# A change to a kernel

A Trainium2 kernel in raw Bass. Each change is traced through the code before it is run; then its result is given, and at the end why.

## The inputs

From the reference program:

~~~python
D_MODEL = 1024
BATCH = 1
SEQ = 256
DEPTH = 2
CHUNK = 64
Q_BLOCK = 128
NORM_EPS = 1e-6
N_MIXERS = 2
N_GDN_LAYERS = (DEPTH + 1) // 2
N_MLA_LAYERS = DEPTH // 2
GDN_K_HEADS = D_MODEL // 128
GDN_V_HEADS = 2 * GDN_K_HEADS
GDN_HEAD_K = 128
GDN_HEAD_V = 128
GDN_CONV = 4
GDN_KEY_DIM = GDN_K_HEADS * GDN_HEAD_K
GDN_VAL_DIM = GDN_V_HEADS * GDN_HEAD_V
GDN_CONV_DIM = 2 * GDN_KEY_DIM + GDN_VAL_DIM
GDN_IN_DIM = GDN_CONV_DIM + GDN_VAL_DIM + 2 * GDN_V_HEADS
MLA_HEADS = D_MODEL // 128
MLA_Q_RANK = 3 * D_MODEL // 8
MLA_KV_RANK = D_MODEL // 4
MLA_NOPE = 128
MLA_ROPE = 64
MLA_V = 128
MLA_IN_DIM = MLA_Q_RANK + MLA_KV_RANK + MLA_ROPE
ROPE_BASE = 10000.0
D_FF = -(-8 * D_MODEL // (3 * 256)) * 256
HEAD_DIM = 64
ROPE_THETA = 10000.0
BLOCK = 128
NEG_INF = -1e30
DA_HEADS = D_MODEL // (2 * HEAD_DIM)
DA_QK = DA_HEADS * 2 * HEAD_DIM
DA_V = DA_HEADS * 2 * HEAD_DIM
WINDOW = 128
SW_HEADS = D_MODEL // HEAD_DIM
SW_KV_HEADS = 4
SW_GROUP = SW_HEADS // SW_KV_HEADS
def setup_inputs(seed=0):
    out = dict(first_inputs(seed))
    for name, value in second_inputs(seed + 1).items():
        if name != "x":
            out[name + "_2"] = value
    return out
def setup_inputs(seed=0):
    import zlib
    import numpy as np
    out = dict(_drawn_inputs(seed))
    spreads = {}
    factors = {'gdn_out_norm': 2.866,
     'mla_q_norm': 8.0,
     'mla_kv_norm': 6.503,
     'ffn_norm_2': 3.323,
     'da_q_norm_2': 5.159,
     'da_k_norm_2': 5.117,
     'da_subln_2': 3.762,
     'kv_norm_2': 8.0,
     'k_norm_2': 8.0,
     'sw_q_norm_2': 8.0,
     'sw_sinks_2': 24.132}
    for name, (base, spread) in spreads.items():
        noise = np.random.default_rng([zlib.crc32(name.encode()), seed]).standard_normal(out[name].shape)
        drawn = base * np.exp(spread * noise) if base else spread * noise
        out[name] = __import__('jax').numpy.asarray(drawn.astype(out[name].dtype))
    for name, factor in factors.items():
        out[name] = (out[name] * factor).astype(out[name].dtype)
    return out
~~~

## The kernel

This version passes the check below. Parts that the changes do not touch are left out, as marked.

~~~python
from contextlib import ExitStack
import math
import concourse.bass as bass
from concourse import mybir
F32 = mybir.dt.float32
F32R = mybir.dt.float32r
I32 = mybir.dt.int32
BF16 = mybir.dt.bfloat16
ALU = mybir.AluOpType
ACT = mybir.ActivationFunctionType
AX_X = mybir.AxisListType.X
P = 128
SEQ = 256
T = SEQ // P
D = 1024
# ... lines 16 to 18 left out
HALF = 512
CHUNK = 64
EPS = 1e-6
# ... lines 22 to 26 left out
GH = 4
# ... lines 28 to 35 left out
HD = 64
DA_HEADS, SW_HEADS, SW_KV = 8, 16, 4
LAMBDA_INIT = 0.8 - 0.6 * math.exp(-0.3 * 0)
RING = 4
SPLIT = 6
# ... lines 41 to 64 left out
class Signals:
    def __init__(self, sem):
# ... lines 67 to 106 left out
        self.sums = sem("sums")
# ... lines 108 to 175 left out
        self.da_copied = sem("da_copied")
        self.qk_scaled = sem("qk_scaled")
        self.qk_roped = sem("qk_roped")
        self.out_sq = sem("out_sq")
        self.lam_sums = sem("lam_sums")
        self.lam_ready = sem("lam_ready")
        self.da_normed = sem("da_normed")
# ... lines 183 to 201 left out
class Rounds:
    def __init__(self, sem, name, rounds, scale, masks, dv, by=None):
# ... lines 204 to 210 left out
        self.end = sem(f"{name}_end")
class Chain:
# ... lines 213 to 218 left out
    def wait(self):
        self.eng.wait_ge(self.sem, self.turn + self.n)
# ... lines 221 to 223 left out
    def end(self, times):
# ... lines 225 to 227 left out
def program(nc, a, out):
    with ExitStack() as ctx:
# ... lines 230 to 235 left out
        B = [psum[:, i * HALF:(i + 1) * HALF] for i in range(8)]
# ... lines 237 to 244 left out
        work = sb("work", 11648)
# ... lines 246 to 258 left out
        def view(region, at, *shape):
            n = 1
            for d in shape:
                n *= d
            flat = region[:, at:at + n]
            names = "abcd"[:len(shape)]
            if len(shape) == 1:
                return flat
            return flat.rearrange(f"p ({' '.join(names)}) -> p {' '.join(names)}",
                                  **{c: d for c, d in zip(names[1:], shape[1:])})
# ... lines 269 to 298 left out
        def gate_and_up(w, r, c):
            halves = w.rearrange("(k p) (m n) -> p k m n", p=P, m=2)
            return 2, HALF, halves[:, 2 * r:2 * r + 2, :, c * 256:(c + 1) * 256]
# ... lines 302 to 314 left out
        for g in range(-1, GROUPS):
# ... lines 316 to 318 left out
            if g >= 0:
                z_piece[g] = add(quarters(a["gdn_w_in"], [(QKV + g * HALF, HALF)]))
# ... lines 321 to 328 left out
        a_da = add(quarters(a["da_w_qkv"], of_width(6, HALF)))
        a_dout = add_projection(a["da_w_o"], 8)
        ffns.append(add_ffn(2, a["w_gate_up_2"][0], a["w_down_2"][0]))
        a_kv = add(quarters(a["w_kv"], of_width(1, HALF)))
        a_swq = add(quarters(a["sw_w_q"], of_width(2, HALF)))
# ... lines 334 to 338 left out
        sg = view(work, 0, 2, T, 256)
        xg = view(work, 1024, T, 2, HALF)
        xy = view(work, 3072, T, D)
        junk, junk_y = view(work, 5120, D), view(work, 6144, D)
# ... lines 343 to 348 left out
        def take(*shape):
# ... lines 350 to 352 left out
            v = view(work, w_at[0], *shape)
# ... lines 354 to 362 left out
        og_junk = view(work, w_at[0] - 2 * GH * GD, T, GH, GD)
        kq_junk = view(work, w_at[0], 2, T * GA, GD)
# ... lines 365 to 390 left out
        l_squares = view(work, 2048, T, QR + KVR)
        l_qrT = view(work, 7936, LH // 2, SEQ)
        lss, lat_rs = cell(2 * T), cell(2 * T)
        at_o = view(work, 0, T, D)
        at_oT = view(parts, 0, 2, 8, SEQ)
        at_s = view(work, 5632, 2, 2, 3 * P)
        at_pT = view(work, 7168, 2, 3 * P)
        at_maps = view(work, 4096, T, 2, P)
        nmax, esum, erecs = ([cell(4).rearrange("p (t j) -> p t j", t=T) for _ in range(2)] for _ in range(3))
        esink = [cell(4).rearrange("p (t j) -> p t j", t=T) for _ in range(4)]
        scratch = view(work, 6400, 4096)
        qk_sq = view(work, 6400, 2, T, HALF)
        rot = view(work, 8448, 4, T, HALF // 2)
        d_qk = view(arena, 0, T, 2048)
        d_v = view(arena, 4096, T, DA_HEADS, 129)
# ... lines 406 to 413 left out
        sw_squares = view(work, 2048, 3, T, HALF)
        q_by = cell(T * 16).rearrange("p (t n) -> p t n", t=T)
        hss = cell(64)
        out_rs = cell(2 * 4 * T).rearrange("p (b n) -> p b n", b=2)
# ... lines 418 to 421 left out
        rotary = view(work, 11264, 3, 2 * T, 32)
# ... lines 423 to 474 left out
        def split_high(act, n):
            if n >= len(pieces):
                return
            act.wait_ge(w_ready[n % RING], landings(n))
            if n >= SPLIT:
                act.wait_ge(s.piece_used, n - SPLIT + 1)
            if n in WEIGHT_GAINS:
                for q, row in enumerate(WEIGHT_GAINS[n]):
                    half = slice(q * HALF, (q + 1) * HALF)
                    last = nc.scalar.activation(piece_slot(w_high, n)[:, half], piece_slot(ring, n)[:, half], ACT.Copy,
                                                scale=gains[:, row:row + 1])
                last.then_inc(s.w_hi, 1)
                return
            nc.scalar.activation(piece_slot(w_high, n), piece_slot(ring, n), ACT.Copy).then_inc(s.w_hi, 1)
        def split_low(dve, n):
            if n >= len(pieces):
                return
            dve.wait_ge(s.w_hi, n + 1)
            if n in WEIGHT_GAINS:
                for q, row in enumerate(WEIGHT_GAINS[n]):
                    half = slice(q * HALF, (q + 1) * HALF)
                    last = nc.vector.scalar_tensor_tensor(piece_slot(w_low, n)[:, half], piece_slot(ring, n)[:, half], gains[:, row:row + 1],
                                                          piece_slot(w_high, n)[:, half].bitcast(F32), ALU.mult, ALU.subtract)
                last.then_inc(s.w_lo, 1)
                return
            nc.vector.tensor_tensor(piece_slot(w_low, n), piece_slot(ring, n), piece_slot(w_high, n).bitcast(F32),
                                    ALU.subtract).then_inc(s.w_lo, 1)
# ... lines 502 to 512 left out
        def transposed(eng, call):
            end = call.base + len(call.fills) - 1
            emptied(eng, end)
            if end:
                emptied(eng, end - 1)
# ... lines 518 to 525 left out
        def fill_banks(pe, call, ready=None):
            for n in range(len(call.fills)):
                if ready:
                    ready(n)
                fill_bank(pe, call, n)
        def empty_bank(eng, call, n, odd):
            outs = call.fills[n][1]
            g = call.base + n
            bank = B[call.banks[n % len(call.banks)]]
            if call.splits >= 0:
                if odd:
                    eng.wait_ge(s.tp_psum, g + 1)
                    for dst, col, n_cols, by in outs:
# ... lines 539 to 541 left out
                else:
                    eng.wait_ge(s.hi, call.splits + n + 1)
                    for dst, col, n_cols, by in outs:
# ... lines 545 to 552 left out
            for dst, col, n_cols, by in outs:
# ... lines 554 to 562 left out
        def pair_fills(source, dst, tiles, by=None):
            fills = []
            for f in range(0, tiles, 2):
# ... lines 566 to 568 left out
                fills.append((ins, [(to, 0, HALF, by)]))
            return fills
        def norm_fills(k):
            name, row = NORM_GAINS[k]
            fills = []
            for b in range(KC // 2):
                ins = [(hn[:, t, (2 * b + q) * P:(2 * b + q + 1) * P], q * SEQ + t * P) for q in range(2) for t in range(T)]
                outs = [(hT[:, :, 2 * b + q, :], q * SEQ, SEQ, gain(name, row + 2 * b + q)) for q in range(2)]
                fills.append((ins, outs))
# ... lines 578 to 580 left out
        tp_lo = add_transposes(pair_fills(lambda t, f: at_o[:, t, f * P:(f + 1) * P], at_oT, 8), [0, 1, 2, 3])
        tp_dq = add_transposes(pair_fills(lambda t, f: d_qk[:, t, f * P:(f + 1) * P], d_qT, 8)
                               + pair_fills(lambda t, f: d_qk[:, t, D + f * P:D + (f + 1) * P], d_kT, 8), [4, 5, 6, 7])
        tp_do = add_transposes(pair_fills(lambda t, f: at_o[:, t, f * P:(f + 1) * P], at_oT, 8, gain("da_subln_2", 0)), [0, 1, 2, 3])
        tp_sq = add_transposes(pair_fills(lambda t, f: w_k2[:, t, f, :, :].rearrange("p a n -> p (a n)"), w_kT, SW_KV)
                               + pair_fills(lambda t, f: w_q[:, t, f * P:(f + 1) * P], w_qT, 8), [4, 5, 6, 7, 0, 1])
        tp_so = add_transposes(pair_fills(lambda t, f: at_o[:, t, f * P:(f + 1) * P], at_oT, 8), [0, 1, 2, 3])
        lat_rounds = Rounds(sem, "la", LH // 2, (NOPE + ROPE) ** -0.5, (None, shade_mla), 128)
        da_rounds = Rounds(sem, "da", DA_HEADS, HD ** -0.5, (None, shade_causal), 128)
        sw_rounds = Rounds(sem, "sw", SW_HEADS // 2, HD ** -0.5, (shade_window, shade_causal), HD, q_by)
        def score_banks(u):
            return psum[:, 2 * u * HALF:(2 * u + 2) * HALF].rearrange("p (j n) -> p j n", j=2)
        def outputs_of(A):
            wide = A.dv + 1
            both_t = psum[:, 6 * HALF:8 * HALF].rearrange("p (t n) -> p t n", t=T)[:, :, 0:2 * wide]
            both_t = both_t.rearrange("p t (j n) -> p t j n", j=2)
            return both_t[:, :, :, 0:A.dv], both_t[:, :, :, A.dv]
# ... lines 598 to 603 left out
        da_chunks = [d_qk[:, :, c * HALF:(c + 1) * HALF] for c in range(4)]
        spare = consts[:, CONST["mask_sw"][0] + 2 * P:CONST["mask_sw"][0] + 3 * P]
        sw_tables = [[tile_.rearrange("p (t n) -> p t n", t=T) for tile_ in tiles_] for tiles_ in (
            [work[:, 11264 + 64 * q:11328 + 64 * q] for q in range(4)],
            [work[:, 11520 + 64 * q:11584 + 64 * q] for q in range(2)] + [spare[:, 64 * q:64 * q + 64] for q in range(2)])]
        def rotate_gained(own, tt, src, dst, tables, steps=(0, 1, 2), read=None):
            n = src.shape[2]
            (x1, x2), (o1, o2) = halves_of(src), halves_of(dst)
            m = [rot[:, q, 0:src.shape[1], 0:n * 32].rearrange("p t (g n) -> p t g n", n=32) for q in range(4)]
            for step in steps[:]:
                if step < 2:
                    for q in (2 * step, 2 * step + 1):
                        own(tt(m[q], (x1, x2, x2, x1)[q], tables[q].unsqueeze(2).to_broadcast([P, src.shape[1], n, 32]), ALU.mult))
                else:
                    own.wait()
                    if read:
# ... lines 620 to 626 stand in the diff
            return hss[:, c * 16:c * 16 + T * n].rearrange("p (t g) -> p t g", t=T)
        def rotate_maps(own, tt, at, side):
            x1, x2 = (at.rearrange("p t (h m two n) -> p t h m two n", m=2, two=2, n=32)[:, :, :, :, e, :] for e in range(2))
            m = [rot[:, q, :, :].rearrange("p t (h m n) -> p t h m n", m=2, n=32) for q in range(4)]
            for q, xx in enumerate((x1, x2, x2, x1)):
                for t in range(T):
                    table = da_tables[:, side, q, t, :, :].unsqueeze(1).to_broadcast([P, 4, 2, 32])
# ... lines 634 to 646 left out
        def rotate_chunk(own, tt, src, dst, pairs=halves_of, table=1):
# ... lines 648 to 674 left out
        def _(pe):
# ... lines 676 to 701 left out
            def by_tokens(n0, cols, acc, free=None, src=hT, k=None, per=2, before=None, half=None):
# ... lines 703 to 719 left out
                for t in range(T):
# ... lines 721 to 724 left out
                    for r in range(KC // per):
# ... lines 726 to 730 left out
                        elif r == 0 and not half:
# ... lines 732 to 735 left out
            def turned(v):
                return lambda b, n, t: v[:, b, n, t * P:(t + 1) * P]
            def projection(pr, src, k=None, ready=None, second=None):
                def part(n, t):
                    w = landed(pe, pr.first + n)
                    for h in range(2):
                        last = mm3(B[4 + 2 * t + h][:, :], [src(b, n, t) for b in range(2)],
                                   [w[b][:, 0, h * HALF:(h + 1) * HALF] for b in range(2)], n == 0, n == pr.nk - 1)
                    return last
                for n in range(pr.pieces - TAIL):
                    if ready:
                        ready(n)
                    part(n, 0)
                    if n == 0 and second:
                        second()
                    part(n, 1).then_inc(s.piece_used, 1)
                for t in range(T):
                    for n in range(pr.pieces - TAIL, pr.pieces):
                        if ready and t == 0:
                            ready(n)
# ... lines 756 to 760 left out
                    if t == 0:
                        last.then_inc(s.sums, 1)
# ... lines 763 to 859 left out
            def beside_level(g, lv):
# ... lines 861 to 867 left out
                elif lv == 2 and more:
# ... lines 869 to 871 left out
                elif lv == 3 and more:
                    tile(at + 4)
                    tile(at + 5)
                elif lv == 4:
# ... lines 876 to 879 left out
                elif lv == 5 and more:
# ... lines 881 to 928 left out
            def ffn(F, k, after=None):
# ... lines 930 to 945 left out
                for t in range(T):
                    turned_in(k, t)
                    for r in range(4):
# ... lines 949 to 951 left out
                        elif r == 0:
# ... lines 953 to 962 left out
                                last.then_inc(s.ffn_mm, 1)
                        last.then_inc(s.piece_used, 1)
                        if r == 1:
                            turn_hidden(c - 1)
                def hidden_in(n):
                    if n == 2:
                        turn_hidden(GU - 1)
# ... lines 970 to 976 stand in the diff
                        for n in range(len(q(i, 0, t))):
                            for j in range(2):
                                mm(B[2 * u + j][:, keys_of(t)], q(i, j, t)[n], k(i, j, t)[n], start=(n == 0), stop=False)
                        for j in range(2):
                            tiles_ = [(kt, A.masks[1 if kt == t else 0]) for kt in range(t + 1)]
                            tiles_ = [(kt, shade) for kt, shade in tiles_ if shade is not None]
                            for n, (kt, shade) in enumerate(tiles_):
                                last = mm(B[2 * u + j][:, (t + kt) * P:(t + kt + 1) * P], ident_b, shade, start=False,
                                          stop=(n == len(tiles_) - 1))
                    last.then_inc(A.scores, 1)
                def turned_maps(i):
                    for j in range(2):
                        pe.wait_ge(A.exps, i * 2 + j + 1)
                        for n in range(3):
                            last = nc.tensor.transpose(B[4 + j][:, n * P:(n + 1) * P], at_s[:, i % 2, j, n * P:(n + 1) * P], ident)
                        last.then_inc(A.pT_psum, 1)
                def values(i):
                    wide = A.dv + 1
                    if i:
                        pe.wait_ge(A.end, i)
                    for j in range(2):
                        pe.wait_ge(A.pT, i * 2 + j + 1)
                        for t in range(T):
                            for kt in range(t + 1):
                                last = mm(B[6 + t][:, j * wide:(j + 1) * wide], at_pT[:, j, (t + kt) * P:(t + kt + 1) * P],
                                          v(i, j, kt), start=(kt == 0), stop=(kt == t))
                    last.then_inc(A.o_psum, 1)
                def turned_out(n):
                    if first_in:
                        first_in(n)
                    else:
# ... lines 1008 to 1013 stand in the diff
                for i in range(A.rounds):
                    turned_maps(i)
                    if beside and beside(i):
                        values(i)
                        again()
                        scores(i + 2)
                        continue
                    if i + 2 < A.rounds:
                        scores(i + 2)
                    elif outs and i == A.rounds - 1:
# ... lines 1024 to 1026 left out
                if not outs:
                    return None
                def outputs_in(n):
                    for m, at in late:
                        if n == at:
                            turned_out(m)
                    if n % 2 == 0:
                        emptied(pe, outs.base + n // 2)
                return outputs_in
            def all_written(A):
                return lambda: pe.wait_ge(A.end, A.rounds)
            pe.wait_ge(s.ident_loaded, 16)
            pe.wait_ge(s.rows_loaded, 16 * 2)
            nc.tensor.transpose(B[0][:, 0:N_GAINS], work[0:N_GAINS, 0:P], ident[0:N_GAINS, 0:N_GAINS]).then_inc(s.table_psum, 1)
            nc.tensor.transpose(B[1][:, 0:P], work[:, P:2 * P], ident).then_inc(s.table_psum, 1)
# ... lines 1042 to 1150 left out
            lat_in = attention(lat_rounds,
# ... lines 1152 to 1154 left out
            projection(a_lout, turned(at_oT), 3, lat_in, all_written(lat_rounds))
            ffn(ffns[1], 3, 5)
            def turned_in_time(c):
                def before(r):
# ... lines 1159 to 1161 left out
                    if n < 4:
                        pe.wait_ge(s.da_copied, 6 + n)
                    pe.wait_ge(s.qk_roped, n // 2 + 1)
                    fill_bank(pe, tp_dq, n)
                    fill_bank(pe, tp_dq, n + 1)
                return before
            by_tokens(a_da, HALF, lambda t: B[t], k=5)
            for c in range(1, 6):
                by_tokens(a_da + 4 * c, HALF, lambda t: B[(2 * c + t) % 8],
                          lambda t: c >= 4 and pe.wait_ge(s.da_copied, 2 * c + t - 7), before=turned_in_time(c))
            emptied(pe, tp_dq.base + 4)
# ... lines 1173 to 1184 stand in the diff
                if r == 3:
                    pe.wait_ge(s.sw_roped, 1)
                    fill_bank(pe, tp_sq, 0)
                    fill_bank(pe, tp_sq, 1)
            def queries_turned(t, r):
                if (t, r) == (1, 2):
                    pe.wait_ge(s.q_roped, 1)
                    fill_bank(pe, tp_sq, 2)
                    fill_bank(pe, tp_sq, 3)
            by_tokens(a_kv, HALF, lambda t: B[t], k=7)
            by_tokens(a_swq, HALF, lambda t: B[2 + t], before=keys_turned)
            by_tokens(a_swq + 4, HALF, lambda t: B[t], lambda t: pe.wait_ge(s.sw_copied, t + 1), before=queries_turned, half=s.q_half)
# ... lines 1197 to 1210 left out
            outputs_in = attention(sw_rounds,
                                   lambda i, j, t: (w_qT[64 * j:64 * j + 64, i, t * P:(t + 1) * P],),
                                   lambda i, j, t: (w_kT[64 * j:64 * j + 64, i // 2, 0:(t + 1) * P],),
                                   lambda i, j, kt: w_v[:, kt, i // 2, :], tp_so, beside=later_queries, again=more_scores)
            projection(a_sout, turned(at_oT), 8, outputs_in, all_written(sw_rounds))
            ffn(ffns[3], 8)
        @block.scalar
        def _(act):
            f = nc.scalar.activation
            own = Chain(act, s.act_step)
            def norm0():
                f(warm[:, 0:1], seed[:, 8:9], ACT.Sqrt)
                for t in range(T):
                    act.wait_ge(s.x_loaded, 16)
                    f(hn[:, t, :], x[:, t, :], ACT.Square, accum_out=ssq[:, t:t + 1]).then_inc(s.sq_done, 1)
# ... lines 1226 to 1228 left out
                    cols = D if t == 0 else HALF
# ... lines 1230 to 1239 left out
            def square_sums(k, t):
# ... lines 1241 to 1243 left out
                last = f(junk, x[:, t, :], ACT.Square, accum_out=ssq[:, t:t + 1])
                if k == 5:
                    last = f(junk_y, xy[:, t, :], ACT.Square, accum_out=ssq_y[:, t:t + 1])
# ... lines 1247 to 1249 left out
            def projection(pr, k, done=0):
                end = pr.first + pr.pieces
                for n in range(pr.first + done, end - 3):
                    split_high(act, n + SPLIT)
                if k:
                    turned_high(k, 0)
                split_high(act, end - 3 + SPLIT)
                if k:
                    square_sums(k, 0)
                split_high(act, end - 2 + SPLIT)
                split_high(act, end - 1 + SPLIT)
# ... lines 1261 to 1263 left out
            def ffn(F, k, after=None):
# ... lines 1265 to 1277 left out
                for c in range(GU + 1):
# ... lines 1279 to 1283 left out
                    split_high(act, first + SPLIT)
                    split_high(act, first + 1 + SPLIT)
                    if c:
                        high(c - 1)
                    if c < GU:
                        split_high(act, first + 2 + SPLIT)
                        split_high(act, first + 3 + SPLIT)
                projection(F.down, after, 2)
            def attention(A, sink=False, beside=None):
                for i in range(A.rounds):
                    u = i % 2
                    act.wait_ge(A.max, i + 1)
                    if sink:
                        f(esink[i % 4], esink[i % 4], ACT.Exp)
                    for j in range(2):
                        for t in range(T):
                            scale = A.scale if A.by is None else A.by[:, t, 2 * i + j:2 * i + j + 1]
                            last = f(at_s[:, u, j, keys_of(t)], B[2 * u + j][:, keys_of(t)], ACT.Exp, scale=scale,
                                     bias=nmax[u][:, t, j:j + 1])
                        last.then_inc(A.exps, 1)
                    for j in range(2):
                        act.wait_ge(A.pT_psum, i * 2 + j + 1)
                        f(at_pT[:, j, :], B[4 + j][:, 0:3 * P], ACT.Copy).then_inc(A.pT, 1)
                    if beside:
                        beside(i)
            act.dma_start(consts[:, 0:P], a["consts"][:, 0:P]).then_inc(s.ident_loaded, 16)
            act.dma_start(work[0:N_GAINS, 0:P], a["gain_rows"]).then_inc(s.rows_loaded, 16)
            act.dma_start(work[:, P:2 * P], a["gdn_conv_w"].rearrange("k (t n) -> (k t) n", n=P)).then_inc(s.rows_loaded, 16)
            for n in range(SPLIT):
                split_high(act, n)
# ... lines 1314 to 1331 left out
            def tiles(*which):
                for i in which:
                    tap(i)
                for i in which:
                    split_high(act, tile_piece[i] + SPLIT)
# ... lines 1337 to 1340 left out
            def squares_kq(g):
# ... lines 1342 to 1344 left out
                for a_ in range(2):
                    for n in range(T * GA):
                        at = a_ * T * GA + n
                        f(kq_junk[:, a_, n, :], B[(4 if g else 2) + a_][:, n * P:(n + 1) * P], ACT.Square, accum_out=kq_ssq[g % 2][:, at:at + 1])
# ... lines 1349 to 1375 left out
            def output_squares(g):
                act.wait_ge(s.g_end, g + 1)
                for t in range(T):
                    for h in range(GH):
                        last = f(og_junk[:, t, h, :], gd_o[g][:, t, h * GD:(h + 1) * GD], ACT.Square,
                                 accum_out=oss[g % 2][:, t * GH + h:t * GH + h + 1])
                last.then_inc(s.og_sq, 1)
# ... lines 1383 to 1387 left out
            split_high(act, a_ba + SPLIT)
# ... lines 1389 to 1415 left out
            def beside_level(g, lv):
                more = g + 1 < GROUPS
                at = GROUP_TILES * (g + 1)
                if lv == 1 and g:
                    split_high(act, z_piece[g - 1] + 2 + SPLIT)
                    split_high(act, z_piece[g - 1] + 3 + SPLIT)
                    output_squares(g - 1)
                elif lv == 2:
# ... lines 1424 to 1426 left out
                elif lv == 3 and more:
# ... lines 1428 to 1430 left out
                elif lv == 4 and more:
# ... lines 1432 to 1434 left out
                elif lv == 5:
# ... lines 1436 to 1441 left out
                elif lv == 6 and more:
# ... lines 1443 to 1445 left out
            for g in range(GROUPS):
# ... lines 1447 to 1455 left out
                split_high(act, z_piece[g] + SPLIT)
                split_high(act, z_piece[g] + 1 + SPLIT)
            last_z = z_piece[GROUPS - 1]
            split_high(act, last_z + 2 + SPLIT)
            split_high(act, last_z + 3 + SPLIT)
            z_silu(GROUPS - 1)
            output_squares(GROUPS - 1)
            for n in range(6):
                split_high(act, a_gout.first + n + SPLIT)
# ... lines 1465 to 1467 left out
            def lengths(bank, first, cols, at):
                for t in range(T):
                    last = f(l_squares[:, t, first:first + cols], B[bank + t][:, 0:cols], ACT.Square, scale=rs[:, t:t + 1],
                             accum_out=lss[:, at + t:at + t + 1])
# ... lines 1472 to 1491 left out
            for n in range(4):
                split_high(act, a_kvl + n + SPLIT)
# ... lines 1494 to 1499 left out
            split_high(act, a_ql + SPLIT)
            normed(0, QR, KVR, T, 1)
            split_high(act, a_ql + 1 + SPLIT)
# ... lines 1503 to 1505 left out
            split_high(act, a_ql + 2 + SPLIT)
            used(act, a_ql + 3)
            lengths(2, 0, QR, 0)
            split_high(act, a_ql + 3 + SPLIT)
# ... lines 1510 to 1512 left out
            for n in range(2):
                split_high(act, a_kvup + n + SPLIT)
# ... lines 1515 to 1517 left out
            for n in range(2, 4):
                split_high(act, a_kvup + n + SPLIT)
            for c in range(2):
                queries_out(2 * c)
                queries_out(2 * c + 1)
                for n in range(3):
                    split_high(act, a_qup + 3 * c + n + SPLIT)
            empty_banks(act, tp_qr, 1)
            attention(lat_rounds)
# ... lines 1527 to 1529 left out
            def squared(c, bank, cols, before):
                if c >= 2:
                    act.wait_ge(s.hss_inv, before + c - 1)
                for t in range(T):
                    f(qk_sq[:, c % 2, t, 0:cols], bank(t)[:, 0:cols], ACT.Square, scale=rs[:, t:t + 1])
            def root(c, n, before):
                act.wait_ge(s.hss_inv, before + c + 1)
                f(chunk_stat(c, n), chunk_stat(c, n), ACT.Sqrt).then_inc(s.hss_ready, 1)
# ... lines 1538 to 1544 stand in the diff
                if n % 4 < 3:
                    continue
                if c == 0:
                    scaled_in(5)
                used(act, a_da + n)
                banks = [B[(2 * c + t) % 8] for t in range(T)]
                if c < 4:
                    squared(c, lambda t: banks[t], HALF, 0)
# ... lines 1553 to 1565 stand in the diff
            def queries_out(c, t):
                f(w_q[:, t, c * HALF:(c + 1) * HALF], B[(2 * c + t + 2) % 4][:, :], ACT.Copy, scale=rs[:, t:t + 1]).then_inc(s.sw_copied, 1)
            def query_squares(c, t):
                f(sw_squares[:, c, t, :], w_q[:, t, c * HALF:(c + 1) * HALF], ACT.Square).then_inc(s.sw_sq, 1)
            for n in range(12):
                if n == 7:
                    empty_bank(act, tp_sq, 1, 1)
                split_high(act, a_kv + n + SPLIT)
                if n == 3:
                    scaled_in(7)
                    used(act, a_kv + 3)
                    for t in range(T):
                        f(sw_squares[:, 2, t, 0:256], B[t][:, 0:256], ACT.Square, scale=rs[:, t:t + 1]).then_inc(s.sw_sq, 1)
# ... lines 1579 to 1581 left out
                elif n == 7:
# ... lines 1583 to 1597 left out
            attention(sw_rounds, True, lambda i: empty_bank(act, tp_sq, 5, 1) if i == 2 else None)
# ... lines 1599 to 1602 left out
        def _(dve):
            v = nc.vector
            own = Chain(dve, s.dve_step)
            ts, tt, stt = v.tensor_scalar, v.tensor_tensor, v.scalar_tensor_tensor
            def norm0():
                for t in range(T):
                    dve.wait_ge(s.sq_done, t + 1)
                    own(ts(inv[:, t:t + 1], ssq[:, t:t + 1], 1.0 / D, EPS, ALU.mult, ALU.add))
# ... lines 1611 to 1613 left out
                ts(hn[:, 1, HALF:D], x[:, 1, HALF:D], rstd[:, 1:2], None, ALU.mult).then_inc(s.hn_v, 1)
                empty_banks(dve, tp_norm0, 0)
            def residual(pr, t, done):
                if t == 0:
                    dve.wait_ge(s.sums, PROJECTIONS.index(pr.first) + 1)
                else:
                    used(dve, pr.first + pr.pieces - 1)
                for h in range(2):
                    at = x[:, t, h * HALF:(h + 1) * HALF]
# ... lines 1623 to 1641 left out
            def root_of(y, w):
                n_cols = w.shape[1]
                a, b = (c[:, 0:n_cols] for c in newton)
                own(ts(y.bitcast(I32), w.bitcast(I32), -0.5, MAGIC, ALU.mult, ALU.add))
                own.wait()
                for n in range(3):
                    own(stt(a, y, 0.25 ** n, y, ALU.mult, ALU.mult))
                    own.wait()
                    own(tt(b, a, w, ALU.mult))
                    own.wait()
                    own(stt(y, b, -3.0, y, ALU.add, ALU.mult))
                    own.wait()
                return ts(y, y, -0.125, None, ALU.mult)
            def inverse_roots(k):
                dve.wait_ge(s.ssq_done, 2 * TURN[k] + 2)
                own(ts(ssq, ssq, 1.0 / D, EPS, ALU.mult, ALU.add))
                own.wait()
                if k != 5:
                    root_of(rs, ssq).then_inc(s.rs_done, 1)
                    return
                own(root_of(rs_x, ssq))
# ... lines 1663 to 1667 left out
                own(ts(ssq_y, ssq_y, 1.0 / D, EPS, ALU.mult, ALU.add))
                own.wait()
                own(root_of(rs_y, ssq_y))
# ... lines 1671 to 1673 left out
                for t in range(T):
                    last = ts(x[:, t, :], xy[:, t, :], rs_x[:, t:t + 1], None, ALU.mult)
                last.then_inc(s.rs_done, 1)
            def projection(pr, k, done=0):
                end = pr.first + pr.pieces
                for n in range(pr.first + done, end - 4):
                    split_low(dve, n + SPLIT)
# ... lines 1681 to 1684 left out
                ready = s.y_ready if k == 5 else s.x_ready
                residual(pr, 0, ready)
                turned_low(k, 0)
                split_low(dve, end - 4 + SPLIT)
                split_low(dve, end - 3 + SPLIT)
                residual(pr, 1, ready)
                split_low(dve, end - 2 + SPLIT)
                split_low(dve, end - 1 + SPLIT)
                turned_low(k, 1)
                inverse_roots(k)
            def ffn(F, k, after=None):
# ... lines 1696 to 1706 left out
                for c in range(GU + 1):
# ... lines 1708 to 1710 left out
                    split_low(dve, first + SPLIT)
                    split_low(dve, first + 1 + SPLIT)
                    if c:
                        low(c - 1)
                    if c < GU:
                        split_low(dve, first + 2 + SPLIT)
                        split_low(dve, first + 3 + SPLIT)
                projection(F.down, after, 2)
            def attention(A, write, sink=False, turned=None, beside=None, between=None, ended=None):
                outs, sums = outputs_of(A)
                def maxima(i):
                    u = i % 2
                    dve.wait_ge(A.scores, i + 1)
                    for t in range(T):
                        own(v.reduce_max(nmax[u][:, t, :], score_banks(u)[:, :, keys_of(t)], AX_X))
                    own.wait()
                    if not sink:
                        ts(nmax[u], nmax[u], -A.scale, None, ALU.mult).then_inc(A.max, 1)
                        return
                    each = sinks[:, 2 * i:2 * i + 2].unsqueeze(1).to_broadcast([P, T, 2])
                    own(tt(nmax[u], nmax[u], A.by[:, :, 2 * i:2 * i + 2], ALU.mult))
                    own.wait()
                    own(tt(nmax[u], nmax[u], each, ALU.max))
                    own.wait()
                    own(tt(esink[i % 4], each, nmax[u], ALU.subtract))
                    own.wait()
                    ts(nmax[u], nmax[u], -1.0, None, ALU.mult).then_inc(A.max, 1)
                def finished(i):
                    u = i % 2
                    dve.wait_ge(A.o_psum, i + 1)
                    if sink:
                        own(tt(esum[u], sums, esink[i % 4], ALU.add))
                        own.wait()
                    own(v.reciprocal(erecs[u], esum[u] if sink else sums))
                    own.wait()
                    write(i, outs, erecs[u]).then_inc(A.end, 1)
                maxima(0)
                maxima(1)
                for i in range(A.rounds):
                    if between:
                        between(i)
                    if i + 2 < A.rounds:
                        maxima(i + 2)
                    elif turned and i == A.rounds - 1:
                        empty_bank(dve, turned, 0, 0)
                    finished(i)
                    if beside:
                        beside(i)
                if turned:
                    empty_bank(dve, turned, 1, 0)
                    if ended:
                        ended()
                    empty_banks(dve, turned, 0, 2)
            def per_map(e, dv):
                return e.unsqueeze(3).to_broadcast([P, T, 2, dv])
            def lengths(c, sq, n, d):
                own(v.reduce_sum(chunk_stat(c, n), groups(sq, d), AX_X))
                own.wait()
                own(ts(chunk_stat(c, n), chunk_stat(c, n), 1.0 / d, EPS, ALU.mult, ALU.add))
                own.wait()
                v.reciprocal(chunk_stat(c, n), chunk_stat(c, n)).then_inc(s.hss_inv, 1)
            def scaled(c, src, n, before):
                dve.wait_ge(s.hss_ready, before + c + 1)
                return tt(groups(src), groups(src), chunk_stat(c, n).unsqueeze(3).to_broadcast([P, T, n, HD]), ALU.mult)
# ... lines 1775 to 1787 left out
            for n in range(SPLIT):
                split_low(dve, n)
# ... lines 1790 to 1793 left out
            ts(sub, sub, 1.0 - LAMBDA_INIT, None, ALU.mult).then_inc(s.table_ready, 1)
# ... lines 1795 to 1808 left out
            def tiles(*which):
                for i in which:
                    conv(i)
                for i in which:
                    split_low(dve, tile_piece[i] + SPLIT)
            def scales(g):
                u = g % 2
                sums, y = kq_ssq[u], kq_root[u]
                n_k = T * GA
                dve.wait_ge(s.kq_sq, g + 1)
                own(ts(sums, sums, 1e-6, None, ALU.add))
                own.wait()
                own(root_of(y, sums))
                own(v.reciprocal(k_inv[u], sums[:, 0:n_k]))
                own.wait()
                own(tt(k_len[u], sums[:, 0:n_k], y[:, 0:n_k], ALU.mult))
                own(ts(q_inv[u], y[:, n_k:2 * n_k], GD ** -0.5, None, ALU.mult))
# ... lines 1826 to 1862 left out
            def output_roots(g):
                sums = oss[g % 2]
                dve.wait_ge(s.og_sq, g + 1)
                own(ts(sums, sums, 1.0 / GD, EPS, ALU.mult, ALU.add))
                own.wait()
                own(root_of(oss_root[g % 2], sums))
# ... lines 1869 to 1884 left out
            split_low(dve, a_ba + SPLIT)
# ... lines 1886 to 1901 left out
            for n in range(2):
                last = v.reduce_sum(lam[:, n:n + 1], lam_row[:, 128 * n:128 * n + 64], AX_X)
# ... lines 1904 to 1908 left out
            own(ts(lam[:, 3:4], lam[:, 2:3], -LAMBDA_INIT, None, ALU.add))
# ... lines 1910 to 1912 left out
            own(ts(beta, tmp32[2], 1.0, None, ALU.add))
# ... lines 1914 to 1924 left out
            own(ts(neg_eg1, eg1, -1.0, None, ALU.mult))
# ... lines 1926 to 1932 left out
            def beside_level(g, lv):
                more = g + 1 < GROUPS
                at = GROUP_TILES * (g + 1)
                if lv == 1:
                    if g:
                        split_low(dve, z_piece[g - 1] + 2 + SPLIT)
                        split_low(dve, z_piece[g - 1] + 3 + SPLIT)
                    query_products(g)
                elif lv == 2:
# ... lines 1942 to 1945 left out
                elif lv == 3:
# ... lines 1947 to 1950 left out
                elif lv == 4 and more:
                    tiles(at + 4, at + 5)
                elif lv == 5:
# ... lines 1954 to 1959 left out
                elif lv == 6 and more:
                    tiles(at + 7)
            for g in range(GROUPS):
# ... lines 1963 to 1987 left out
                split_low(dve, z_piece[g] + SPLIT)
# ... lines 1989 to 1994 left out
                split_low(dve, z_piece[g] + 1 + SPLIT)
# ... lines 1996 to 2004 left out
            split_low(dve, last_z + 2 + SPLIT)
            split_low(dve, last_z + 3 + SPLIT)
            output_roots(GROUPS - 1)
            gated(GROUPS - 1)
            for n in range(6):
                split_low(dve, a_gout.first + n + SPLIT)
# ... lines 2011 to 2013 left out
            def latent_roots(at, cols, done):
                dve.wait_ge(s.lss_done, done)
                own(ts(lss[:, at:at + T], lss[:, at:at + T], 1.0 / cols, EPS, ALU.mult, ALU.add))
                own.wait()
                own(root_of(lat_rs[:, at:at + T], lss[:, at:at + T]))
# ... lines 2019 to 2029 left out
            def queries_turned(c):
# ... lines 2031 to 2033 left out
                raw = psum[:, 6 * c * HALF:(6 * c + 2) * HALF].rearrange("p (t n) -> p t n", t=T)[:, :, 0:SEQ]
                rotate_chunk(own, tt, groups(raw), l_qr[:, :, 4 * c:4 * c + 4, :], evens_odds, 0).then_inc(s.qr_ready, 1)
            v.memset(l_v[:, :, :, P:P + 1], 1.0)
            for n in range(4):
                split_low(dve, a_kvl + n + SPLIT)
# ... lines 2039 to 2044 left out
            split_low(dve, a_ql + SPLIT)
            split_low(dve, a_ql + 1 + SPLIT)
            latents_low(kv_latents(), 1)
            split_low(dve, a_ql + 2 + SPLIT)
            latent_roots(0, QR, 2)
            split_low(dve, a_ql + 3 + SPLIT)
            values_out(0)
            for n in range(2):
                split_low(dve, a_kvup + n + SPLIT)
            latents_low(q_latents(), 2)
            values_out(1)
            for n in range(2, 4):
                split_low(dve, a_kvup + n + SPLIT)
            queries_turned(0)
            for n in range(3):
                split_low(dve, a_qup + n + SPLIT)
            queries_turned(1)
            empty_banks(dve, tp_qr, 0)
            for n in range(3, 6):
                split_low(dve, a_qup + n + SPLIT)
            def lat_write(i, outs, e):
                return tt(at_o[:, :, 2 * i * P:2 * (i + 1) * P].rearrange("p t (j n) -> p t j n", j=2), outs, per_map(e, P), ALU.mult)
            attention(lat_rounds, lat_write, turned=tp_lo)
            projection(a_lout, 3)
            ffn(ffns[1], 3, 5)
            v.memset(d_v[:, :, :, P:P + 1], 1.0)
            dve.wait_ge(s.da_tables, 1)
# ... lines 2072 to 2078 stand in the diff
                    lengths(c, qk_sq[:, c % 2, :, :], 8, HD)
                elif n % 4 == 1 and 1 <= c <= 4:
                    own(scaled(c - 1, da_chunks[c - 1], 8, 0))
                elif n % 4 == 2 and 1 <= c <= 4:
                    own.wait()
                    if c > 1:
                        dve.wait_ge(s.qk_roped, c - 1)
                    rotate_maps(own, tt, da_chunks[c - 1], (c - 1) // 2).then_inc(s.qk_roped, 1)
            def da_write(i, outs, e):
                own(ts(e[:, :, 1], e[:, :, 1], lam[:, 3:4], None, ALU.mult))
                own.wait()
# ... lines 2090 to 2118 stand in the diff
                at = chunk_stat(0, SW_KV)
                dve.wait_ge(s.sw_sq, T)
                own(v.reduce_sum(at, groups(sw_squares[:, 2, :, 0:256]), AX_X))
                own.wait()
                own(ts(at, at, 1.0 / HD, EPS, ALU.mult, ALU.add))
                own.wait()
                own(root_of(hss[:, 16:16 + T * SW_KV], hss[:, 0:T * SW_KV]))
                own.wait()
            def keys_roped():
                by = chunk_stat(1, SW_KV).unsqueeze(3).to_broadcast([P, T, SW_KV, HD])
# ... lines 2129 to 2134 left out
            def query_roots(c):
                at = chunk_stat(0, 8)
                dve.wait_ge(s.sw_sq, T + T * (c + 1))
                own(v.reduce_sum(at, groups(sw_squares[:, c, :, :]), AX_X))
                own.wait()
                own(ts(at, at, 1.0 / HD, EPS, ALU.mult, ALU.add))
                own.wait()
                own(root_of(hss[:, 16:16 + T * 8], hss[:, 0:T * 8]))
                own.wait()
                own(ts(q_by[:, :, 8 * c:8 * c + 8], chunk_stat(1, 8), HD ** -0.5, None, ALU.mult))
                own.wait()
            def queries_of(c, t=None):
                at = groups(w_q[:, :, c * HALF:(c + 1) * HALF])
# ... lines 2148 to 2150 left out
            for n in range(12):
                if n == 7:
                    empty_bank(dve, tp_sq, 0, 0)
                split_low(dve, a_kv + n + SPLIT)
# ... lines 2155 to 2157 left out
                elif n == 7:
# ... lines 2159 to 2168 left out
            def later_queries(i):
# ... lines 2170 to 2173 left out
                elif i == 1:
                    rotate_gained(own, tt, queries_of(1, 1), queries_of(1, 1), tables, (2,), lambda: dve.wait_ge(s.sw_sq, 6)).then_inc(s.q_roped, 1)
                    query_roots(1)
                elif i == 2:
                    empty_bank(dve, tp_sq, 4, 0)
            def sw_write(i, outs, e):
                return tt(at_o[:, :, i * P:(i + 1) * P].rearrange("p t (j n) -> p t j n", j=2), outs, per_map(e, HD), ALU.mult)
            attention(sw_rounds, sw_write, True, tp_so, between=later_queries)
# ... lines 2182 to 2184 left out
        def _(pool):
            gp = nc.gpsimd
            own = Chain(pool, s.pool_step)
            ts, tt, copy = gp.tensor_scalar, gp.tensor_tensor, gp.tensor_copy
# ... lines 2189 to 2192 left out
            for n in range(4):
                own(ts(ang[:, n, :], const("inv_freq"), posf[:, n:n + 1], None, ALU.mult))
            own.wait()
            own(ts(turn_, ang, 1.0 / (2 * math.pi), ROUND, ALU.mult, ALU.add))
            own.wait()
            own(ts(turn_, turn_, -ROUND, None, ALU.add))
            own.wait()
            for part in TWO_PI:
                own(ts(m1, turn_, -part, None, ALU.mult))
# ... lines 2202 to 2204 left out
            own(ts(turn_, ang, math.pi / 2, None, ALU.add))
            own.wait()
            own(ts(m1, turn_, 1.0 / (2 * math.pi), ROUND, ALU.mult, ALU.add))
            own.wait()
            own(ts(m1, m1, -ROUND, -2 * math.pi, ALU.add, ALU.mult))
# ... lines 2210 to 2212 left out
            own(ts(turn_, turn_, PI_IN, -PI_IN, ALU.min, ALU.max))
            ts(ang, ang, PI_IN, -PI_IN, ALU.min, ALU.max).then_inc(s.angles, 1)
# ... lines 2215 to 2226 left out
            def roped(chunks, gains_, before):
                for c, gain_ in enumerate(gains_):
# ... lines 2229 to 2231 left out
                    own(tt(at, at, gain_.unsqueeze(1).unsqueeze(1).to_broadcast([P, T, HALF // wide, wide]), ALU.mult))
# ... lines 2233 to 2249 left out
        at, cols = CONST[name]
# ... lines 2251 to 2288 left out
~~~

## The check

Each version is built for the chip and then run in the instruction-level simulator with its race detector on. The run must end, and the outputs must be finite and agree with the reference within bounds. A version can fail by a data race, a semaphore race, a deadlock, NaN or inf, wrong values, a read of memory that it has not written, or a refusal by the build. The simulator fills memory that was never written with NaN and refuses most reads of bytes that still belong to an earlier tile.

## Change 1, to the kernel above

~~~diff
--- before.py
+++ after.py
@@ -620,7 +620,7 @@
                         read()
                     own(tt(o1, m[0], m[1], ALU.subtract))
                     return tt(o2, m[2], m[3], ALU.add)
-        da_sq = view(work, 2048, 2, T, HALF)
+        da_sq = view(work, 2048, DA_HEADS, T, P)
         def half_heads(v, b):
             return v[:, :, b * HALF:(b + 1) * HALF].rearrange("p t (h n) -> p t h n", n=128)
         def chunk_stat(c, n):
@@ -970,7 +970,7 @@
                     if n % 2 == 0:
                         pe.wait_ge(s.ffn_act, at + n + 2)
                 projection(F.down, turned(aT), after, hidden_in)
-            def attention(A, q, k, v, outs=None, ready=None, first_in=None, late=((2, 0), (3, 2)), beside=None, again=None):
+            def attention(A, q, k, v, outs=None, ready=None, first_in=None, late=((2, 0), (3, 2)), beside=None, again=None, second=None):
                 def scores(i):
                     u = i % 2
                     for t in range(T):
@@ -1008,6 +1008,8 @@
                         pe.wait_ge(A.end, A.rounds * (n + 1) // 4)
                     fill_bank(pe, outs, n)
                 scores(0)
+                if second:
+                    second()
                 scores(1)
                 if ready:
                     ready()
@@ -1173,12 +1175,12 @@
             emptied(pe, tp_dq.base + 5)
             def da_in():
                 transposed(pe, tp_dq)
-            pe.wait_ge(s.da_copied, 12)
+            pe.wait_ge(s.da_copied, 10)
             outputs_in = attention(da_rounds,
                                    lambda i, j, t: (d_qT[64 * j:64 * j + 64, i, t * P:(t + 1) * P],),
                                    lambda i, j, t: (d_kT[64 * j:64 * j + 64, i, 0:(t + 1) * P],),
                                    lambda i, j, kt: d_v[:, kt, i, :], tp_do, da_in,
-                                   lambda n: pe.wait_ge(s.da_normed, n // 2 + 1), ((2, 3), (3, 3)))
+                                   lambda n: pe.wait_ge(s.da_normed, n // 2 + 1), ((2, 3), (3, 3)), second=lambda: pe.wait_ge(s.da_copied, 12))
             projection(a_dout, turned(at_oT), 6, outputs_in, all_written(da_rounds))
             ffn(ffns[2], 6, 7)
             def keys_turned(r):
@@ -1538,7 +1540,8 @@
             for n in range(24):
                 if n in (16, 18, 20, 23):
                     empty_bank(act, tp_dq, {16: 1, 18: 3, 20: 5, 23: 7}[n], 1)
-                split_high(act, a_da + n + SPLIT)
+                if n < 23:
+                    split_high(act, a_da + n + SPLIT)
                 c = n // 4
                 if n % 4 == 1 and 1 <= c <= 4:
                     root(c - 1, 8, 0)
@@ -1553,13 +1556,22 @@
                 for t in range(T):
                     dst = groups(d_qk[:, :, c * HALF:(c + 1) * HALF], P)[:, t] if c < 4 else d_v[:, t, 4 * c - 16:4 * c - 12, 0:P]
                     f(dst, quads(banks[t][:, :]), ACT.Copy, scale=rs[:, t:t + 1]).then_inc(s.da_copied, 1)
-            def output_squares(b):
-                act.wait_ge(da_rounds.end, 4 * b + 4)
-                f(da_sq[:, b, :, :], at_o[:, :, b * HALF:(b + 1) * HALF], ACT.Square).then_inc(s.out_sq, 1)
-            attention(da_rounds, beside=lambda i: output_squares(0) if i == 4 else None)
+            def output_squares(h):
+                act.wait_ge(da_rounds.end, h + 1)
+                for t in range(T):
+                    at = 16 * (h // 4) + 4 * t + h % 4
+                    last = f(da_sq[:, h, t, :], at_o[:, t, h * P:(h + 1) * P], ACT.Square, accum_out=hss[:, at:at + 1])
+                last.then_inc(s.out_sq, 1)
+            def beside_round(i):
+                if i == 0:
+                    split_high(act, a_da + 23 + SPLIT)
+                elif i >= 2:
+                    output_squares(i - 2)
+            attention(da_rounds, beside=beside_round)
             empty_bank(act, tp_do, 0, 1)
             empty_bank(act, tp_do, 1, 1)
-            output_squares(1)
+            for h in range(6, DA_HEADS):
+                output_squares(h)
             empty_banks(act, tp_do, 1, 2)
             projection(a_dout, 6)
             ffn(ffns[2], 6, 7)
@@ -2072,7 +2084,8 @@
             for n in range(24):
                 if n in (16, 18, 20, 23):
                     empty_bank(dve, tp_dq, {16: 0, 18: 2, 20: 4, 23: 6}[n], 0)
-                split_low(dve, a_da + n + SPLIT)
+                if n < 23:
+                    split_low(dve, a_da + n + SPLIT)
                 c = n // 4
                 if n % 4 == 3 and c < 4:
                     dve.wait_ge(s.da_copied, 2 * c + 2)
@@ -2090,29 +2103,22 @@
                 own(tt(at_maps, outs, per_map(e, P), ALU.mult))
                 own.wait()
                 return tt(at_o[:, :, i * P:(i + 1) * P], at_maps[:, :, 0, :], at_maps[:, :, 1, :], ALU.add)
-            def output_sums(b):
-                at = chunk_stat(b, 4)
-                dve.wait_ge(s.out_sq, b + 1)
-                own(v.reduce_sum(at, da_sq[:, b, :, :].rearrange("p t (h n) -> p t h n", n=128), AX_X))
-                own.wait()
-                own(ts(at, at, 1.0 / 128, EPS, ALU.mult, ALU.add))
-                own.wait()
             def output_norm(b):
-                at, y = half_heads(at_o, b), out_rs[:, b, :]
-                own(root_of(y, hss[:, b * 16:b * 16 + 4 * T]))
+                sums, y, at = hss[:, b * 16:b * 16 + 4 * T], out_rs[:, b, :], half_heads(at_o, b)
+                dve.wait_ge(s.out_sq, 4 * b + 4)
+                own(ts(sums, sums, 1.0 / 128, EPS, ALU.mult, ALU.add))
+                own.wait()
+                own(root_of(y, sums))
                 own.wait()
                 by = y.rearrange("p (t h) -> p t h", t=T).unsqueeze(3).to_broadcast([P, T, 4, 128])
                 dve.wait_ge(da_rounds.end, 4 * b + 4)
                 tt(at, at, by, ALU.mult).then_inc(s.da_normed, 1)
-            def da_beside(i):
-                if i == 5:
-                    output_sums(0)
+            def between_rounds(i):
+                if i == 1:
+                    split_low(dve, a_da + 23 + SPLIT)
                 elif i == 6:
                     output_norm(0)
-            def da_ended():
-                output_sums(1)
-                output_norm(1)
-            attention(da_rounds, da_write, turned=tp_do, beside=da_beside, ended=da_ended)
+            attention(da_rounds, da_write, turned=tp_do, between=between_rounds, ended=lambda: output_norm(1))
             projection(a_dout, 6)
             ffn(ffns[2], 6, 7)
             def key_roots():
~~~

### Trace

1. The diff, in order.
- `da_sq`: shape becomes `DA_HEADS, T, P`, at `work` 2048.
- PE `attention`: new argument `second`, called between `scores(0)` and `scores(1)`.
- PE call: the wait on `da_copied` drops from 12 to 10, and 12 moves into `second`. Banks B0 to B3.
- ACT and DVE piece loops: the split of piece `a_da + 29` leaves trip `n == 23`.
- ACT: squares are taken per head with `accum_out` into `hss`, `out_sq` rises once per head, and the deferred `split_high` sits in `beside_round(0)`.
- DVE: `output_sums` is removed, `output_norm` waits on `out_sq` itself, and it moves to `between` at `i == 6`. The deferred `split_low` is at `i == 1`.

2. `da_sq`. 8·2·128 = 2048 elements, columns 2048 to 4095, the same extent as 2·2·512. `at_o` is 0 to 2047 and `at_maps` starts at 4096, so neither overlaps. The slice `da_sq[:, h, t, :]` is [128, 128], matching `at_o[:, t, h * P:(h + 1) * P]`. An earlier tenant, `xy` (3072 to 5119), was consumed before `rs_done` for k = 5, and ACT writes here only after `da_rounds.end`, which DVE raises later in its chain.

3. PE banks. Are B0 and B1 free at `da_copied >= 10`? ACT uses `B[(2 * c + t) % 8]` and increments once per (c, t). Chunk 4 gives increments 9 and 10 from B0, B1; chunk 5 gives 11 and 12 from B2, B3. `scores(0)` writes `B[2 * u + j]` with u = 0, so B0, B1. `scores(1)` writes B2, B3 after `second` waits for 12. ACT reading B2 while PE writes B0 touches different banks, and the Trainium skill's PSUM page puts the collision rule on the same bank and quadrant. `maxima(0)` reads B0, B1 after `A.scores` is 1, while PE moves to B2, B3. This closes.

4. What else did the wait for 12 cover? `scores(0)` needs tile 0 of `d_qT` (fill 0) and of `d_kT` (fill 4, the first of the second `pair_fills`). `emptied(pe, tp_dq.base + 4)` and `base + 5` stand before the call. Fill 0 shares bank 4 with fill 4; the body of `fill_bank` is left out, but the kept emptied waits stay where they were. Fills 6 and 7 are covered by `da_in` through `transposed`, called after `scores(1)`; round 1 needs tile 1, again fills 0 and 4. `d_v` (chunks 4 and 5) is read first in `values(0)`, after the wait for 12. Nothing lost.

5. Deferred split, order. ACT trips 0 to 22 split pieces up to `a_da + 28`; `beside_round(0)` does `a_da + 29`; `projection(a_dout, 6)` starts at `a_dout.first + SPLIT` = `a_da + 30`, as `a_da` has 24 pieces. The sequence of `w_hi` counts is intact. DVE runs the same sequence. Piece `a_da + 29` is piece 5 of `a_dout`, used only in the later projection.

6. Deferred split, deadlock. ACT in `beside_round(0)` waits `piece_used >= a_da + 24`, which PE reaches with its chunk 5 products, before attention. Its load depends on earlier splits only, as far as the printed ring of four indicates. DVE at `between(1)` waits `w_hi >= a_da + 30`. DVE has by then done `finished(0)`, which needs `o_psum` 1, hence `pT` 2, which ACT gives in round 0 before `beside_round(0)`. ACT needs `max` 1 for that, given before the loop. No cycle. The `w_low` slot reuse is ordered through `w_hi` after `piece_used`.

7. `accum_out` columns. `at = 16 * (h // 4) + 4 * t + h % 4`: h = 0 gives 0 and 4; h = 3 gives 3 and 7; h = 4 gives 16 and 20; h = 7 gives 19 and 23. `sums` is `hss[:, 0:8]` for b = 0 and 16 to 23 for b = 1, all written. `out_rs` is read as `(t h)`, which agrees with 4t + h. Scale 1/128 and `EPS` remain, so values are unchanged apart from summing order. `accum_out` starting afresh is shown by `oss[g % 2]`, reused across groups.

8. Does ACT's write of `hss` collide with older uses? `scaled(0)` and `scaled(1)` read those columns on DVE under `own`, followed by `own.wait()`. ACT writes only after `end >= 1`, far later on DVE. In round 6 ACT writes columns 16 and 20 while DVE may be working on 0 to 7: disjoint bytes.

9. `out_sq` counts. One increment per head, on the t = 1 activation; the Trainium skill's PSUM page calls the ScalarE queue strict FIFO, and the single `last.then_inc` covers the t = 0 one in the same queue. `output_norm(0)` waits 4, heads 0 to 3; `output_norm(1)` waits 8. The single incrementing engine is ACT, so the waits are unambiguous. `at_o` is overwritten in place only after those counts, so ACT's reads are finished, and ACT reads head h only after `end >= h + 1`.

10. Deadlock around the norm. Trips: `beside_round(2)` does head 0 needing `end` 1; round 5 does head 3 needing `end` 4; round 7 does head 5 needing `end` 6. DVE at `between(6)` has finished round 5, so `end` is 6, and waits for ACT's round 5. That round needs `max` 6 (given at i = 3), PE's `turned_maps(5)` and `values(4)`, which needs `end` 4. All are earlier. `da_normed` 1 then lets PE fill banks 0 and 1 of `tp_do`.

11. The tail. DVE at i = 7 runs `empty_bank(dve, turned, 0, 0)`, waiting on ACT's high part; ACT does that after `output_squares(5)`, with `end` 6 already present. ACT empties 0 and 1, then heads 6 and 7 wait for `end` 7 and 8. `end` 8 comes from `finished(7)`, which precedes DVE's `empty_bank` of bank 1. `output_norm(1)` then gets `out_sq` 8, and PE's late fills at piece 3 get `da_normed` 2. The exact place of `turned_out(0)` and `(1)` beside `values(7)` is left out; both need only `da_normed` 1, so either order clears.

12. DVE neighbours. With `output_sums` gone, its `out_sq` wait moves into `output_norm` in front of the first read; the `ts` on `sums`, `root_of` and the multiply are each separated by `own.wait()`. The `da_rounds.end` wait still precedes the multiply of `at_o`. After attention, `sw_squares` and `key_roots` reuse these bytes behind `out_sq` 8.

13. Weighing: no fault remains. The riskiest new access is `scores(0)` into B0, B1 with chunk 5 not yet copied, closed by `pe.wait_ge(s.da_copied, 10)` and the bank map of step 3. The version is expected to pass.

Verdict before the run: it passes the check (chance of passing: 90 in 100).

### Result

The version passed the check. It also gave the right result on a Trainium2 chip.

## Why change 1 passed

A near version deadlocked:

~~~text
DeadlockException: Deadlock detected!
simulate(): machine quiescent with 64 timeline(s) still parked — deadlock:
  core 0 I-11078: parked on SemWait { wait: SyncWait { sync_type: semaphore, id: 237, ant_name: Some("da_max"), wait_mode: sem_ge_imm, wait_value: Some(1), wait_reg: None }, receive_overhead_ns: 8 }
  core 0 I-14033: parked on SemWait { wait: SyncWait { sync_type: semaphore, id: 114, ant_name: Some("w_hi"), wait_mode: sem_ge_imm, wait_value: Some(253), wait_reg: None }, receive_overhead_ns: 7 }
[cut]
~~~

From that version to this one:

~~~diff
--- before.py
+++ after.py
@@ -1563,6 +1563,10 @@
                     last = f(da_sq[:, h, t, :], at_o[:, t, h * P:(h + 1) * P], ACT.Square, accum_out=hss[:, at:at + 1])
                 last.then_inc(s.out_sq, 1)
-            attention(da_rounds, beside=lambda i: output_squares(i - 2) if i >= 2 else None)
-            split_high(act, a_da + 23 + SPLIT)
+            def beside_round(i):
+                if i == 0:
+                    split_high(act, a_da + 23 + SPLIT)
+                elif i >= 2:
+                    output_squares(i - 2)
+            attention(da_rounds, beside=beside_round)
             empty_bank(act, tp_do, 0, 1)
             empty_bank(act, tp_do, 1, 1)
@@ -2081,5 +2085,6 @@
                 if n in (16, 18, 20, 23):
                     empty_bank(dve, tp_dq, {16: 0, 18: 2, 20: 4, 23: 6}[n], 0)
-                split_low(dve, a_da + n + SPLIT)
+                if n < 23:
+                    split_low(dve, a_da + n + SPLIT)
                 c = n // 4
                 if n % 4 == 3 and c < 4:
@@ -2109,6 +2114,10 @@
                 dve.wait_ge(da_rounds.end, 4 * b + 4)
                 tt(at, at, by, ALU.mult).then_inc(s.da_normed, 1)
-            attention(da_rounds, da_write, turned=tp_do, between=lambda i: output_norm(0) if i == 6 else None,
-                      ended=lambda: output_norm(1))
+            def between_rounds(i):
+                if i == 1:
+                    split_low(dve, a_da + 23 + SPLIT)
+                elif i == 6:
+                    output_norm(0)
+            attention(da_rounds, da_write, turned=tp_do, between=between_rounds, ended=lambda: output_norm(1))
             projection(a_dout, 6)
             ffn(ffns[2], 6, 7)
~~~

The most fragile place is the late split of piece `a_da + 29`, which ties ACT and DVE both ways. DVE's `split_low` waits for `w_hi` from ACT's `split_high`, while ACT's `attention` waits for `A.max` from DVE's `maxima`.

In the near version DVE still ran `split_low` at trip 23, before `maxima(0)`, and ACT ran the matching `split_high` after its whole attention. The message shows both ends: `da_max` wanted at 1 and `w_hi` wanted at 253. That is `a_da + 23 + SPLIT + 1`, so `a_da` is 223. Likely I-11078 is ACT's round 0 and I-14033 is DVE's `split_low`.

Here `if n < 23` lets DVE reach `maxima(0)`. ACT splits at `i == 0`, waiting for the piece's load and for `piece_used` 247, which is all of `a_da`'s products. DVE takes the low part at `i == 1`, after `maxima(0)` to `maxima(2)` and `finished(0)`. Leaving ACT's split after attention would block DVE before `maxima(3)`, and ACT's round 3 with it (not run). The rule, that in-order queues must not wait on each other's later instructions, comes from the code and the message.

The trace in hindsight. Step 6 decided it: DVE's wait for `a_da + 30` is met by ACT's `beside_round(0)`, whose `max` 1 is "given before the loop". Recounted, that wait is 253, as in the message, and ACT's `piece_used` wait is 247. Steps 4 and 11 rested partly on left-out lines, the body of `fill_bank` and the place of `turned_out`, and step 6 on the load ring. Step 9 rests on "strict FIFO" to cover completion of the t = 0 square. The pass under the race detector shows no race there in the simulator, and the chip run gave the right result.

To carry over. When a producer and consumer pair on two in-order engines is moved around a loop in which the engines also wait on each other, place both halves on the round timeline and check that neither waits for something behind the other's wait.
